# A change to a kernel

A Trainium2 kernel in Tile for eight cores. Each change is traced through the code before it is run; then its result is given, and at the end why.

## The inputs

From the reference program:

~~~python
D_MODEL = 1024
BATCH = 1
SEQ = 512
DEPTH = 1
CHUNK = 64
LEFT_CHUNKS = 8
BAND = (LEFT_CHUNKS + 1) * CHUNK
HEAD_DIM = 64
N_HEADS_A = 8
N_HEADS_B = 8
WIDTH_A = N_HEADS_A * HEAD_DIM
WIDTH_B = N_HEADS_B * HEAD_DIM
MIX_WIDTH = WIDTH_A + WIDTH_B
REL_CLIP = 128
N_REL = 2 * REL_CLIP + 1
SB_BLOCK = 128
MEM_LEN = 256
N_HEADS_MEM = 4
HEAD_DIM_MEM = D_MODEL // N_HEADS_MEM
N_EXPERTS = 32
TOP_K = 4
D_FF = D_MODEL
SWIGLU_LIMIT = 7.0
SWIGLU_ALPHA = 1.702
MOE_BLOCK = 128
LN_EPS = 1e-5
RMS_EPS = 1e-6
DEEPNORM_ALPHA = (2.0 * DEPTH) ** 0.25
DEEPNORM_BETA = (8.0 * DEPTH) ** -0.25
NEG_INF = -1e30
kernel_name = "hybrid_chunked_stickbreaking_memxattn_moe"
_drawn_inputs = setup_float32
def setup_float32(seed: int = 0) -> dict:
    key = jax.random.key(0)
    ks = jax.random.split(key, 20)
    def normal(k, shape, scale):
        return jax.random.normal(k, shape, jnp.float32) * scale
    beta = DEEPNORM_BETA
    x = normal(ks[0], (BATCH, SEQ, D_MODEL), 1.0)
    mem = normal(ks[1], (BATCH, MEM_LEN, D_MODEL), 1.0)
    col_scale = jnp.concatenate([
        jnp.ones((2 * WIDTH_A,), jnp.float32), jnp.full((WIDTH_A,), beta, jnp.float32),
        jnp.ones((2 * WIDTH_B,), jnp.float32), jnp.full((WIDTH_B,), beta, jnp.float32)])
    w_in = normal(ks[2], (DEPTH, D_MODEL, 3 * MIX_WIDTH), D_MODEL ** -0.5) * col_scale
    rel_bias = normal(ks[3], (DEPTH, N_HEADS_A, N_REL), 0.1)
    g_group_a = 1.0 + normal(ks[4], (DEPTH, WIDTH_A), 0.01)
    g_group_b = 1.0 + normal(ks[5], (DEPTH, WIDTH_B), 0.01)
    w_out = normal(ks[6], (DEPTH, MIX_WIDTH, D_MODEL), MIX_WIDTH ** -0.5 * beta)
    w_q_mem = normal(ks[7], (DEPTH, D_MODEL, D_MODEL), D_MODEL ** -0.5)
    kv_scale = jnp.concatenate([jnp.ones((D_MODEL,), jnp.float32), jnp.full((D_MODEL,), beta, jnp.float32)])
    w_kv_mem = normal(ks[8], (DEPTH, D_MODEL, 2 * D_MODEL), D_MODEL ** -0.5) * kv_scale
    w_o_mem = normal(ks[9], (DEPTH, D_MODEL, D_MODEL), D_MODEL ** -0.5 * beta)
    w_router = normal(ks[10], (DEPTH, D_MODEL, N_EXPERTS), D_MODEL ** -0.5)
    b_router = normal(ks[11], (DEPTH, N_EXPERTS), 0.01)
    w_gate_up = normal(ks[12], (DEPTH, N_EXPERTS, D_MODEL, 2 * D_FF), D_MODEL ** -0.5)
    b_gate_up = normal(ks[13], (DEPTH, N_EXPERTS, 2 * D_FF), 0.01)
    w_down = normal(ks[14], (DEPTH, N_EXPERTS, D_FF, D_MODEL), D_FF ** -0.5 * beta)
    b_down = normal(ks[15], (DEPTH, N_EXPERTS, D_MODEL), 0.01)
    ln_g = 1.0 + normal(ks[16], (DEPTH, 3, D_MODEL), 0.01)
    ln_b = normal(ks[17], (DEPTH, 3, D_MODEL), 0.01)
    return {"x": x, "mem": mem, "w_in": w_in, "rel_bias": rel_bias, "g_group_a": g_group_a,
            "g_group_b": g_group_b, "w_out": w_out, "w_q_mem": w_q_mem, "w_kv_mem": w_kv_mem,
            "w_o_mem": w_o_mem, "w_router": w_router, "b_router": b_router, "w_gate_up": w_gate_up,
            "b_gate_up": b_gate_up, "w_down": w_down, "b_down": b_down, "ln_g": ln_g, "ln_b": ln_b}
def setup_float32(seed=0):
    import zlib
    import numpy as np
    out = dict(_drawn_inputs(seed))
    spreads = {}
    factors = {'g_group_a': 7.757, 'g_group_b': 5.345, 'b_router': 3.312, 'b_gate_up': 8.0, 'b_down': 8.0}
    for name, (base, spread) in spreads.items():
        noise = np.random.default_rng([zlib.crc32(name.encode()), seed]).standard_normal(out[name].shape)
        drawn = base * np.exp(spread * noise) if base else spread * noise
        out[name] = jnp.asarray(drawn.astype(out[name].dtype))
    for name, factor in factors.items():
        out[name] = (out[name] * factor).astype(out[name].dtype)
    return out
def setup_inputs():
    return {k: jnp.asarray(v).astype(jnp.bfloat16) for k, v in setup_float32(0).items()}
~~~

## The kernel

This version passes the check below. Parts that the changes do not touch are left out, as marked.

~~~python
import concourse.bass as bass
import concourse.tile as tile
from concourse import mybir
from concourse.dve_ops import TENSOR_MUL_SAT
BF = mybir.dt.bfloat16
F32 = mybir.dt.float32
I32 = mybir.dt.int32
ACTF = mybir.ActivationFunctionType
ALU = mybir.AluOpType
AX = mybir.AxisListType
ENG = mybir.EngineType
GROUPS = [list(range(8))]
ALPHA = 2.0 ** 0.25
NEG = -1e30
def input_shard_spec():
    return {
        "mem": (None, "hbm", None),
        "w_q_mem": (None, None, ("core_a", "core_b")),
        "w_o_mem": (None, ("core_a", "core_b"), None),
        "rel_bias": (None, ("core_a", "core_b", "hbm"), None),
        "w_gate_up": (None, ("core_a", "core_b", "hbm"), None, None),
        "b_gate_up": (None, ("core_a", "core_b", "hbm"), None),
        "w_down": (None, ("core_a", "core_b", "hbm"), None, None),
        "b_down": (None, ("core_a", "core_b", "hbm"), None),
    }
def kernel(tc, ins, outs):
# ... lines 27 to 29 left out
    P = 128
# ... lines 31 to 36 left out
    def ps(shape, dt=F32, name="ps"):
        return psum.tile(shape, dt, name=name, tag="ps")
# ... lines 39 to 44 left out
    def cst(shape, dt, name):
        return const.tile(shape, dt, name=name)
    top.enter_context(tc.manual_schedule(engines={ENG.PE, ENG.DVE, ENG.Activation, ENG.SP}))
    wz = cst([P, 512], BF, "wz")
    nc.vector.memset(wz[:], 0.0)
    def warm(n):
        pw = ps([P, 512], name="pw")
        for _ in range(n):
            nc.tensor.matmul(pw[:], lhsT=wz[:, 0:P], rhs=wz[:], start=True, stop=True)
# ... lines 54 to 63 left out
    x_sb = ap_.tile([P, 4, 1024], BF, name="x_sb")
# ... lines 65 to 67 left out
    wi = ap_.tile([P, 8, 3, 2, 64], BF, name="wi")
    wv = ins["w_in"][0].rearrange("(ko p) (g c) -> p ko g c", p=P, g=6)
    def load_wi(*gs):
        for g in gs:
            nc.sync.dma_start(out=wi[:, :, g % 3, g // 3, :], in_=wv[:, :, g, bass.ds(pid * 64, 64)])
    load_wi(0, 3)
    mem_sb = ap_.tile([P, 1024], BF, name="mem_sb")
    wkv = wring.tile([P, 8, 512], BF, name="wkv", tag="wp")
    wqo = wring.tile([P, 8, 512], BF, name="wqo", tag="wp")
# ... lines 77 to 79 left out
    lng = cst([P, 2, 512], BF, "lng")
    lnb = cst([P, 2, 512], BF, "lnb")
# ... lines 82 to 86 left out
    v_dram = nc.dram_tensor("v_scratch", [640], BF)
    vline = ap_.tile([1, 640], BF, name="vline")
    strip = ap_.tile([P, 512], BF, name="strip")
# ... lines 90 to 123 left out
    qaz = ap_.tile([P, 512], BF, name="qaz")
    qbz = ap_.tile([P, 512], BF, name="qbz")
# ... lines 126 to 156 left out
    iota1 = cst([P, 512], F32, "iota1")
    sel = cst([P, 2, 32], BF, "sel")
    thr = cst([P, 3, 4], F32, "thr")
    bonus = cst([P, 4], F32, "bonus")
    def late_constants():
        nc.gpsimd.iota(iota1[:], [[1, 512]], base=1, channel_multiplier=0, allow_small_or_imprecise_dtypes=True)
        nc.gpsimd.memset(sel[:], 0.0)
        for i in range(3):
            nc.gpsimd.memset(thr[:, i, :], 128.0 * (i + 1))
        for e in range(4):
            nc.gpsimd.memset(bonus[:, e:e + 1], 3.0 - e + (0 if e else 16384.0))
        for jj in range(2):
            sj = sel[:, jj, jj * 16:(jj + 1) * 16]
            for r in range(8):
                nc.gpsimd.affine_select(out=sj, in_=sj, pattern=[[-1, 16]], compare_op=ALU.not_equal, fill=1.0, base=-16 * r, channel_multiplier=1)
    pieces = {}
    order = []
    flying = []
    throttle = [True]
    def stream(dst, src):
        if throttle and len(flying) >= 3:
            nc.values_load_multi_w_load_instructions(flying.pop(0), engines=[ENG.SP], skip_runtime_bounds_check_because="only waits for the load")
        nc.sync.dma_start(out=dst, in_=src)
        flying.append(dst[0:1, 0, 0:2].bitcast(I32))
    wo_v = ins["w_out"][0]
    for h in range(2):
        cs = slice(h * 512, (h + 1) * 512)
        t = wring.tile([P, 8, 512], BF, name="wp", tag="wp")
# ... lines 185 to 198 left out
    def load_next(n):
        for _ in range(n):
            if not queue:
                return
            key = queue.pop(0)
            kind, h = key[0], key[-1]
            e = order[key[1] - 1] if key[1] else 0
            src = ins["w_down" if kind == "d" else "w_gate_up"][0][bass.ds(e, 1)].rearrange("o k c -> (o k) c")
            c0 = h * 512 + (1024 if kind == "u" else 0)
            v = src.rearrange("(k p) c -> p k c", p=P)
            t = wring.tile([P, 8, 512], BF, name="wp", tag="wp")
            pieces[key] = t
            for g in range(2):
                stream(t[:, g * 4:(g + 1) * 4, :], v[:, g * 4:(g + 1) * 4, c0:c0 + 512])
    def hold(ap):
        nc.values_load_multi_w_load_instructions(ap, engines=[ENG.SP], skip_runtime_bounds_check_because="only waits for the data")
    def wcols(k, g):
        return wi[:, k, g].rearrange("p a e -> p (a e)")
    xT = ap_.tile([P, 8, 512], BF, name="xT")
# ... lines 218 to 225 left out
    kab = ap_.tile([P, 512], BF, name="kab")
# ... lines 227 to 235 left out
    nc.scalar.copy(out=kab[:, 256:512], in_=pk[:, 256:512])
    W = [512 - b * P for b in range(4)]
    zs, t1s, t2s, t3s, sps, wts = {}, {}, {}, {}, {}, {}
    ss, nms, pes, sms, pns = {}, {}, {}, {}, {}
    def z_scores(b):
        n = W[b]
        z = zs[b] = ps([P, 512], name="z")
        nc.tensor.matmul(z[:, 0:n], lhsT=kab[:, b * P:(b + 1) * P], rhs=qbz[:, b * P:512], start=True, stop=False)
        nc.tensor.matmul(z[:, 0:P], lhsT=ident[:], rhs=maskb[:], start=False, stop=True)
    def z_min(b):
        t1s[b] = ap_.tile([P, 512], F32, name=f"t1_{b}")
        nc.vector.tensor_scalar(out=t1s[b][:, 0:W[b]], in0=zs[b][:, 0:W[b]], scalar1=40.0, scalar2=None, op0=ALU.min)
    def z_exp(b):
        t2s[b] = t1s[b]
        nc.scalar.activation(out=t2s[b][:, 0:W[b]], in_=t1s[b][:, 0:W[b]], func=ACTF.Exp)
    def z_ln(b):
        t3s[b] = t1s[b]
        nc.scalar.activation(out=t3s[b][:, 0:W[b]], in_=t2s[b][:, 0:W[b]], func=ACTF.Ln, bias=c_one[:])
    def z_sp(b):
        n = W[b]
        sps[b] = ap_.tile([P, 512], BF, name=f"sp{b}")
        nc.vector.tensor_tensor(out=sps[b][:, 0:n], in0=t3s[b][:, 0:n], in1=zs[b][:, 0:n], op=ALU.max)
    def z_sum(b):
        n = W[b]
        for b2 in range(b, -1, -1):
            nc.tensor.matmul(zs[b2][:, W[b2] - n:W[b2]], lhsT=(ltri if b2 == b else nones)[:], rhs=sps[b][:, 0:n], start=False, stop=(b == 3), skip_group_check=True)
    def z_weights(b):
        n = W[b]
        wts[b] = ap_.tile([P, 512], BF, name=f"wt{b}")
        nc.scalar.activation(out=wts[b][:, 0:n], in_=zs[b][:, 0:n], func=ACTF.Exp)
    def a_scores(i):
        n = (i + 1) * P
        s = ss[i] = ps([P, 512], name="s")
        nc.tensor.matmul(s[:, 0:n], lhsT=qaz[:, i * P:(i + 1) * P], rhs=kab[:, 0:n], start=True, stop=False)
        nc.tensor.matmul(s[:, 0:n], lhsT=anti[:], rhs=strip[:, 512 - n:512], start=False, stop=True)
    def a_max(i):
        n = (i + 1) * P
        nms[i] = aw.tile([P, 1], F32, name="nm")
        nc.vector.reduce_max(out=nms[i][:], in_=ss[i][:, 0:n], axis=AX.X, negate=True)
    def a_exp(i):
        n = (i + 1) * P
        pes[i] = aw.tile([P, 512], BF, name="pe")
        sms[i] = aw.tile([P, 1], F32, name="sm")
        nc.scalar.activation(out=pes[i][:, 0:n], in_=ss[i][:, 0:n], func=ACTF.Exp, bias=nms[i][:], accum_out=sms[i][:])
    def a_norm(i):
        n = (i + 1) * P
        ri = aw.tile([P, 1], F32, name="ri")
        nc.vector.reciprocal(out=ri[:], in_=sms[i][:])
        pns[i] = aw.tile([P, 512], BF, name="pn")
        nc.vector.tensor_scalar(out=pns[i][:, 0:n], in0=pes[i][:, 0:n], scalar1=ri[:], scalar2=None, op0=ALU.mult)
    tps, pTs = {}, {}
    def a_turn(i):
        tps[i] = ps([P, 4, P], BF, name="tp")
        for b in range(i + 1):
            nc.tensor.transpose(tps[i][:, b, :], pns[i][:, b * P:(b + 1) * P], ident[:])
    def a_copy(i):
        pTs[i] = aw.tile([P, 4, P], BF, name="pT")
        nc.vector.tensor_copy(out=pTs[i][:, 0:i + 1, :], in_=tps[i][:, 0:i + 1, :])
    def a_out(i):
        for b in range(i + 1):
            nc.tensor.matmul(po[0:64, i * P:(i + 1) * P], lhsT=v_sb[:, b, 0:64], rhs=pTs[i][:, b, :], start=(b == 0), stop=(b == i))
    def b_out(b):
        nc.tensor.matmul(po[64:128, b * P:512], lhsT=v_sb[:, b, 64:128], rhs=wts[b][:, 0:W[b]], start=(b == 0), stop=(b == 3))
    memT = kvp.tile([P, 8, P], BF, name="memT")
    kvT = kvp.tile([P, 4, P], BF, name="kvT")
    wqT = kvp.tile([P, 2, 8, P], BF, name="wqT")
    mn = kvp.tile([P, 2048], BF, name="mn")
    mps = {}
    def mem_turn():
        mps["t"] = ps([P, 8, P], BF)
        for k in range(8):
            nc.tensor.transpose(mps["t"][:, k, :], mem_sb[:, k * P:(k + 1) * P], ident[:])
    def wq_turn(e):
        mps["q", e] = ps([P, 8, P], BF)
        for k in range(8):
            nc.tensor.transpose(mps["q", e][:, k, :], wq[:, k, e * P:(e + 1) * P], ident[:])
    def mem_kv(i):
        if i == 0:
            mps["kv"] = ps([P, 4, P])
        for k in range(8):
            nc.tensor.matmul(mps["kv"][:, i, :], lhsT=wkv[:, k, i * P:(i + 1) * P], rhs=memT[:, k, :], start=(k == 0), stop=(k == 7))
    def mem_m(h):
        mps["m", h] = ps([P, 4, P])
        for k in range(4):
            for e in range(2):
                nc.tensor.matmul(mps["m", h][:, k, :], lhsT=wqT[:, e, h * 4 + k, :], rhs=kvT[:, e, :], start=(e == 0), stop=(e == 1))
    def mem_n(h):
        mps["n", h] = ps([P, 512])
        for e in range(2):
            nc.tensor.matmul(mps["n", h][:], lhsT=kvT[:, 2 + e, :], rhs=wo[:, e, h * 512:(h + 1) * 512], start=(e == 0), stop=(e == 1))
# ... lines 326 to 330 left out
    v_sb = ap_.tile([P, 4, P], BF, name="v_sb")
# ... lines 332 to 348 left out
    nc.scalar.copy(out=v_sb[:], in_=pv[:])
    nc.scalar.copy(out=memT[:], in_=mps["t"][:])
# ... lines 351 to 375 left out
    a_exp(1)
    nc.vector.tensor_copy(out=wqT[:, 1], in_=mps["q", 1][:])
    a_out(3)
    mem_kv(1)
# ... lines 380 to 388 left out
    a_exp(0)
    nc.scalar.copy(out=kvT[:], in_=mps["kv"][:])
    a_turn(1)
    a_out(2)
# ... lines 393 to 398 left out
    oT = kvp.tile([P, 8, 64], F32, name="oT")
# ... lines 400 to 402 left out
    for h in range(2):
        mem_n(h)
    for h, eng in enumerate((nc.scalar.mul, nc.vector.tensor_scalar)):
        o, i = mn[:, h * 512:(h + 1) * 512], mps["m", h][:].rearrange("p k c -> p (k c)")
        if h:
            nc.vector.tensor_scalar(out=o, in0=i, scalar1=1.0 / 16, scalar2=None, op0=ALU.mult)
        else:
            nc.scalar.mul(o, i, 1.0 / 16)
    nc.scalar.copy(out=mn[:, 1024:1536], in_=mps["n", 0][:])
    nc.vector.tensor_copy(out=mn[:, 1536:2048], in_=mps["n", 1][:])
    orx = kvp.tile([P, 8, 64], F32, name="orx")
    MN = [wring.tile([P, 8, 512], BF, name="mnx", tag="wp") for _ in range(4)]
    cs1 = ExitStack()
    cc1 = cs1.enter_context(tc.collective(replica_groups=GROUPS, shared_outs=[orx[:]] + [t[:] for t in MN], sems=3))
    inc_o = cc1.remote_dma_broadcast_einops(orx[:], oT[:], remote_sem=cc1.sems[1], rearrange="R p S f -> S p R f")
    inc_mn = []
    for g in range(2):
        inc_mn.append(sum(cc1.remote_dma_broadcast_einops(MN[i][:], mn[:, i * 512:(i + 1) * 512], remote_sem=cc1.sems[2 * g], repeat="R p f -> S p R f") for i in (2 * g, 2 * g + 1)))
    load_next(1)
    for i in range(4):
        hold(mn[0:1, i * 512:i * 512 + 2].bitcast(I32))
    load_next(4)
    late_constants()
    gT = cst([P, 8], F32, "gT")
    meta = cst([P, 4, 32], F32, "meta")
    bguf, bdnf, pos1, g4f = meta[:, :, 0:16], meta[:, :, 16:24], meta[:, :, 24:28], meta[:, :, 28:32]
    pms_ = ps([P, P], BF)
    nc.tensor.transpose(pms_[:, 0:96], mrow[:], ident[0:96, 0:96])
    nc.tensor.transpose(pms_[:, 96:104], grow[:], ident[0:8, 0:8])
    bgv = pms_[:, 0:64].rearrange("p (e f) -> p e f", e=4)
    nc.vector.tensor_copy(out=gT[:], in_=pms_[:, 96:104])
    nc.vector.tensor_copy(out=bdnf, in_=pms_[:, 64:96].rearrange("p (e f) -> p e f", e=4))
    nc.vector.tensor_copy(out=meta[:, :, 0:8], in_=bgv[:, :, 0:8])
    nc.vector.tensor_scalar(out=meta[:, :, 8:16], in0=bgv[:, :, 8:16], scalar1=7.0, scalar2=None, op0=ALU.add)
    wr_f = cst([P, 8, 32], F32, "wr_f")
    nc.gpsimd.tensor_copy(out=wr_f[:], in_=wr_b[:])
    att.close()
    row = ExitStack()
    rp = row.enter_context(tc.sbuf_pool(name="row", bufs=1))
    rw = row.enter_context(tc.sbuf_pool(name="roww", bufs=2))
    def residual(terms):
        acc = [ps([P, 256], name="acc") for _ in range(2)]
        for c in range(2):
            for i, (m, res) in enumerate(terms):
                nc.tensor.matmul(acc[c][:], lhsT=m[:], rhs=res[:, c * 256:(c + 1) * 256], start=(i == 0), stop=False, skip_group_check=True)
        return acc
    def rows_mm(acc, lhs, name):
        for k in range(8):
            for c in range(2):
                for h in range(2):
                    nc.tensor.matmul(acc[c][h * 64:(h + 1) * 64, :], lhsT=lhs(k), rhs=pieces[(name, h)][:, k, c * 256:(c + 1) * 256], start=False, stop=(k == 7), skip_group_check=True)
    cc1.wait_inc(cc1.sems[1], inc_o, acquire=[orx[:]])
    sq = rp.tile([P, 8, 64], BF, name="sq")
    nc.scalar.activation(out=sq[:, 0:4, :], in_=orx[:, 0:4, :], func=ACTF.Square)
    nc.vector.tensor_tensor(out=sq[:, 4:8, :], in0=orx[:, 4:8, :], in1=orx[:, 4:8, :], op=ALU.mult)
    og = rp.tile([P, 8, 64], F32, name="og")
    nc.vector.tensor_tensor(out=og[:], in0=orx[:], in1=gT[:].unsqueeze(2).broadcast_to([P, 8, 64]), op=ALU.mult)
    pms = ps([P, 64])
    for h in range(8):
        nc.tensor.matmul(pms[:], lhsT=bones[:], rhs=sq[:, h, :], start=(h == 0), stop=(h == 7))
    acc1 = residual([(alpha_hi, xres), (alpha_lo, xres)])
    rstd = rp.tile([P, 64], F32, name="rstd")
    lnr = rp.tile([P, 64], F32, name="lnr")
    nc.scalar.activation(out=lnr[:], in_=pms[:], func=ACTF.Ln, bias=c_rms[:])
    nc.scalar.activation(out=rstd[:], in_=lnr[:], func=ACTF.Exp, scale=-0.5)
    on = rp.tile([P, 8, 64], BF, name="on")
    nc.vector.tensor_tensor(out=on[:], in0=og[:], in1=rstd[:].unsqueeze(1).broadcast_to([P, 8, 64]), op=ALU.mult)
    def layer_norm(acc, l, outs_):
        st = rw.tile([P, 2, 2], F32, name="st")
        rsq = rw.tile([P, 2, 256], BF, name="rsq")
        for c in range(2):
            nc.scalar.activation(out=rsq[:, c], in_=acc[c][:], func=ACTF.Square, accum_out=st[:, c, 1:2])
            nc.vector.reduce_sum(out=st[:, 1 - c, 0:1], in_=acc[1 - c][:], axis=AX.X)
        pm = ps([P, 2])
        for c in range(2):
            nc.tensor.matmul(pm[:], lhsT=pairm[:], rhs=st[:, c, :], start=(c == 0), stop=(c == 1))
        warm(8)
        m2 = rw.tile([P, 2], F32, name="m2")
        nc.vector.tensor_copy(out=m2[:], in_=pm[:])
        nv = rw.tile([P, 1], F32, name="nv")
        nc.vector.tensor_scalar(out=nv[:], in0=m2[:, 0:1], scalar1=m2[:, 0:1], scalar2=1e-5, op0=ALU.mult, op1=ALU.subtract)
        rs = rw.tile([P, 1], F32, name="rs")
        ls = rw.tile([P, 1], F32, name="ls")
        nc.scalar.activation(out=ls[:], in_=nv[:], func=ACTF.Ln, scale=-1.0, bias=m2[:, 1:2])
        nc.scalar.activation(out=rs[:], in_=ls[:], func=ACTF.Exp, scale=-0.5)
        t = rw.tile([P, 512], F32, name="t")
        for c in range(2):
            cs = slice(c * 256, (c + 1) * 256)
            nc.vector.scalar_tensor_tensor(out=t[:, cs], in0=acc[c][:], scalar=m2[:, 0:1], in1=lng[:, l, cs], op0=ALU.subtract, op1=ALU.mult)
        for o in outs_:
            nc.vector.scalar_tensor_tensor(out=o, in0=t[:], scalar=rs[:], in1=lnb[:, l, :], op0=ALU.mult, op1=ALU.add)
    warm(4)
    for g in range(2):
        cc1.wait_inc(cc1.sems[2 * g], inc_mn[g], acquire=[t[:] for t in MN[2 * g:2 * g + 2]])
    cs1.close()
    rows_mm(acc1, lambda k: on[:, k, :], "wout")
    warm(5)
    x1 = rp.tile([P, 512], F32, name="x1")
    x1b = rp.tile([P, 512], BF, name="x1b")
    layer_norm(acc1, 0, [x1b[:], x1[:]])
    pt = ps([P, 4, P], BF)
    for k in range(4):
        nc.tensor.transpose(pt[:, k, :], x1b[:, k * P:(k + 1) * P], ident[:])
    x1T = rp.tile([P, 4, 2, 64], BF, name="x1T")
    nc.vector.tensor_copy(out=x1T[:].rearrange("p k h t -> p k (h t)"), in_=pt[:])
    pss = [ps([P, 256], name="pss") for _ in range(2)]
    for hl in range(2):
        for k in range(8):
            for hh in range(2):
                c = hh * 4 + hl * 2
                nc.tensor.matmul(pss[hl][hh * 64:(hh + 1) * 64, :], lhsT=x1T[:, k % 4, k // 4, :], rhs=MN[k // 4][:, c:c + 2, (k % 4) * P:(k % 4 + 1) * P], start=(k == 0), stop=(k == 7))
    acc2 = residual([(identa, x1)])
    nm2 = rp.tile([P, 2], F32, name="nm2")
    pme = rp.tile([P, 2, 256], BF, name="pme")
    sm2 = rp.tile([P, 2], F32, name="sm2")
    ri2 = rp.tile([P, 2], F32, name="ri2")
    pmn = rp.tile([P, 2, 256], BF, name="pmn")
    for hl in range(2):
        nc.vector.reduce_max(out=nm2[:, hl:hl + 1], in_=pss[hl][:], axis=AX.X, negate=True)
    for hl in range(2):
        nc.scalar.activation(out=pme[:, hl, :], in_=pss[hl][:], func=ACTF.Exp, bias=nm2[:, hl:hl + 1], accum_out=sm2[:, hl:hl + 1])
        nc.vector.reciprocal(out=ri2[:, hl:hl + 1], in_=sm2[:, hl:hl + 1])
        nc.vector.tensor_scalar(out=pmn[:, hl, :], in0=pme[:, hl, :], scalar1=ri2[:, hl:hl + 1], scalar2=None, op0=ALU.mult)
    ptm = ps([P, 4, P], BF)
    for c in range(4):
        nc.tensor.transpose(ptm[:, c, :], pmn[:, c // 2, (c % 2) * P:(c % 2 + 1) * P], ident[:])
    pmT = rp.tile([P, 4, P], BF, name="pmT")
    nc.vector.tensor_copy(out=pmT[:], in_=ptm[:])
    warm(3)
    for h in range(2):
        pieces[("vwo", h)] = MN[2 + h]
    rows_mm(acc2, lambda k: pmT[:, k % 4, k // 4 * 64:(k // 4 + 1) * 64], "vwo")
    warm(5)
    x2 = keep.tile([P, 512], F32, name="x2")
    msg = keep.tile([P, 512], BF, name="msg")
    gmsg = keep.tile([64, 32], BF, name="gmsg")
    layer_norm(acc2, 1, [x2[:], msg[:]])
    ev0 = keep.tile([P, 4, 512], BF, name="ev0")
    ev1 = keep.tile([P, 4, 512], BF, name="ev1")
    evg = keep.tile([P, 4, 32], BF, name="evg")
    ptx = [ps([P, 2, P], F32, name="ptx") for _ in range(2)]
    for k in range(4):
        nc.tensor.transpose(ptx[k // 2][:, k % 2, :], x2[:, k * P:(k + 1) * P], identf[:])
    x2T = rp.tile([P, 4, 2, 64], F32, name="x2T")
    nc.vector.tensor_copy(out=x2T[:, 0:2].rearrange("p k h t -> p k (h t)"), in_=ptx[0][:])
    nc.scalar.copy(out=x2T[:, 2:4].rearrange("p k h t -> p k (h t)"), in_=ptx[1][:])
    plg = ps([64, 32])
    for c in range(8):
        nc.tensor.matmul(plg[:], lhsT=x2T[:, c % 4, c // 4, :], rhs=wr_f[:, c, :], start=(c == 0), stop=(c == 7))
    lg = rp.tile([64, 32], F32, name="lg")
    nc.vector.tensor_tensor(out=lg[:], in0=br[:], in1=plg[:], op=ALU.add)
    warm(14)
    m8 = rp.tile([64, 8], F32, name="m8")
    nc.vector.max(out=m8[:], in_=lg[:])
    nmx = rp.tile([64, 1], F32, name="nmx")
    nc.vector.tensor_scalar(out=nmx[:], in0=m8[:, 0:1], scalar1=-1.0, scalar2=None, op0=ALU.mult)
    el = rp.tile([64, 32], F32, name="el")
    nc.scalar.activation(out=el[:], in_=lg[:], func=ACTF.Exp, bias=nmx[:])
    gs = rp.tile([64, 32], F32, name="gs")
    gsum = rp.tile([64, 1], F32, name="gsum")
    nc.vector.scalar_tensor_tensor(out=gs[:], in0=lg[:], scalar=m8[:, 3:4], in1=el[:], op0=ALU.is_ge, op1=ALU.mult, accum_out=gsum[:])
    gri = rp.tile([64, 1], F32, name="gri")
    nc.vector.reciprocal(out=gri[:], in_=gsum[:])
    nc.vector.tensor_scalar(out=gmsg[:], in0=gs[:], scalar1=gri[:], scalar2=None, op0=ALU.mult)
    wsilu = rp.tile([1, 1], F32, name="wsilu")
    nc.scalar.activation(out=wsilu[:], in_=el[0:1, 0:1], func=ACTF.Silu)
    with tc.collective(replica_groups=GROUPS, shared_outs=[ev0[:], ev1[:], evg[:]], sems=1) as cc:
        i1 = cc.remote_dma_broadcast_einops(ev0[:], msg[0:64, :], remote_sem=cc.sems[0], repeat="R (j q) f -> S (R q) j f", sizes={"j": 4})
        i2 = cc.remote_dma_broadcast_einops(ev1[:], msg[64:128, :], remote_sem=cc.sems[0], repeat="R (j q) f -> S (R q) j f", sizes={"j": 4})
        i3 = cc.remote_dma_broadcast_einops(evg[:], gmsg[:], remote_sem=cc.sems[0], repeat="R (j q) f -> S (R q) j f", sizes={"j": 4})
        cc.wait_inc(cc.sems[0], i1 + i2 + i3, acquire=[ev0[:], ev1[:], evg[:]])
    hold(evg[0:1, 0, 0:2].bitcast(I32))
    throttle.clear()
    load_next(1)
    row.close()
    kvs.close()
    moe = ExitStack()
    mp = moe.enter_context(tc.sbuf_pool(name="moe", bufs=1))
    rw = mp
    SM = [mp.tile([P, 4, 512], BF, name=f"S{i}") for i in range(2)] * 2
    GT = [mp.tile([P, 4, 512], BF, name=f"GT{i}") for i in range(2)]
    yS = [mp.tile([P, 4, 1024], BF, name=f"yS{i}") for i in range(2)]
    xg = mp.tile([P, 8, 512], BF, name="xg", tag="A")
    hT = mp.tile([P, 8, 512], BF, name="hT", tag="B")
    yT = mp.tile([P, 8, 512], BF, name="yT")
    sg = [mp.tile([P, 512], BF, name=f"sg{i}") for i in range(2)]
    up = [mp.tile([P, 512], BF, name=f"up{i}") for i in range(2)]
    gl = [mp.tile([P, 512], BF, name=f"gl{i}") for i in range(2)]
    u0 = [mp.tile([P, 512], BF, name=f"u0{i}") for i in range(2)]
    acc = [mp.tile([P, 4, 512], BF, name=f"accm{h}") for h in range(2)]
    keys, srt = mp.tile([P, 8], F32, name="keys"), mp.tile([P, 8], F32, name="srt")
    nc.vector.memset(keys[:, 4:8], -1.0)
    nc.vector.memset(SM[0][:], 0.0)
    nc.gpsimd.memset(SM[1][:], 0.0)
    for t in GT:
        nc.gpsimd.memset(t[:, 1:4, :], 0.0)
    nc.gpsimd.memset(yT[:], 0.0)
    mk = mp.tile([P, 4, 4], BF, name="mk")
    nc.vector.tensor_scalar(out=mk[:], in0=evg[:, :, bass.ds(pid * 4, 4)].rearrange("p j e -> p e j"), scalar1=0.0, scalar2=None, op0=ALU.is_gt)
    nc.vector.tensor_copy(out=g4f, in_=evg[:, :, bass.ds(pid * 4, 4)].rearrange("p j e -> p e j"))
    dg = mp.tile([P, 4, 4, P], BF, name="dg")
    pn_ = ps([P, 4])
    for j in range(4):
        nc.tensor.matmul(pn_[:], lhsT=onesb[:], rhs=mk[:, :, j], start=(j == 0), stop=(j == 3))
    ppf = ps([P, 4, 4])
    for j in range(4):
        nc.tensor.matmul(ppf[:, :, j], lhsT=utri[:], rhs=mk[:, :, j], start=True, stop=(j == 0))
        for j2 in range(j):
            nc.tensor.matmul(ppf[:, :, j], lhsT=onesb[:], rhs=mk[:, :, j2], start=False, stop=(j2 == j - 1))
    nreg0 = mp.tile([P, 1], I32, name="nreg0")
    nc.vector.tensor_scalar(out=nreg0[:], in0=pn_[:, 0:1], scalar1=1.0, scalar2=None, op0=ALU.max)
    ki, pi = mp.tile([P, 4], I32, name="ki"), mp.tile([P, 4], I32, name="pi")
    nreg = mp.tile([P, 16], I32, name="nreg")
    nc.vector.scalar_tensor_tensor(out=keys[:, 0:4], in0=pn_[:], scalar=4.0, in1=bonus[:], op0=ALU.mult, op1=ALU.add)
    nc.vector.max(out=srt[:], in_=keys[:])
    nc.vector.tensor_copy(out=ki[:], in_=srt[:, 0:4])
    nc.vector.tensor_scalar(out=pi[:], in0=ki[:], scalar1=3, scalar2=3, op0=ALU.bitwise_and, op1=ALU.bitwise_xor)
    nc.vector.scalar_tensor_tensor(out=pos1, in0=ppf[:], scalar=1.0, in1=mk[:], op0=ALU.add, op1=ALU.mult)
    fl = mp.tile([P, 3, 4], F32, name="fl")
    def expert_regs(engines):
        return nc.values_load_multi_w_load_instructions(pi[0:1, 1:4], engines=engines, min_val=0, max_val=3, skip_runtime_bounds_check_because="two bits of an index")[1]
    order.extend(expert_regs([ENG.SP]))
    load_next(6)
    def sort_experts():
        nc.vector.tensor_scalar(out=ki[:], in0=ki[:], scalar1=2, scalar2=1023, op0=ALU.arith_shift_right, op1=ALU.bitwise_and)
        nc.vector.tensor_scalar(out=nreg[:, 0:4], in0=ki[:], scalar1=1, scalar2=None, op0=ALU.max)
        for i, r in enumerate(expert_regs([ENG.DVE])):
            nc.vector.tensor_copy(out=sm_[:, i + 1:i + 2, :], in_=meta[:, bass.ds(r, 1), :])
        nc.vector.tensor_tensor(out=fl[:], in0=ki[:].unsqueeze(1).broadcast_to([P, 3, 4]), in1=thr[:], op=ALU.is_gt)
        nc.vector.tensor_scalar(out=nreg[:, 4:16], in0=fl[:].rearrange("p s e -> p (s e)"), scalar1=127.0, scalar2=1.0, op0=ALU.mult, op1=ALU.add)
    sm_ = mp.tile([P, 4, 32], F32, name="sm_")
    nc.vector.tensor_copy(out=sm_[:, 0, :], in_=meta[:, 0, :])
    bguf, bdnf, pos1, g4f = sm_[:, :, 0:16], sm_[:, :, 16:24], sm_[:, :, 24:28], sm_[:, :, 28:32]
    engs = {ENG.PE: nc.tensor, ENG.DVE: nc.vector, ENG.Activation: nc.scalar}
    shp = {}
    def load_shapes(eng, src, keys_):
        _, vals = nc.values_load_multi_w_load_instructions(
            src, engines=[eng], min_val=1, max_val=512,
            skip_runtime_bounds_check_because="a count of 512 tokens clamped to at least 1, or 1 + 127 * {0, 1}")
        for s in sorted(set(s for _, s in keys_)):
            es = [(e, v) for (e, s_), v in zip(keys_, vals) if s_ == s]
            for fam in ((0,) if s == 0 else ((1, 2) if eng == ENG.PE else (2,))):
                n0 = len([1 for k in shp if k[0] == eng])
                regs = [engs[eng].shape_register(n0 + i) for i in range(len(es))]
                engs[eng].move_shape(regs, [[(1, v), (128, 4)] if fam == 2 else [(1, v)] for _, v in es])
                for r, (e, _) in zip(regs, es):
                    shp[(eng, e, s, fam)] = r
    def dyn(ap, eng, e, s, fam):
        return ap.shape_from_register(shp[(eng, e, s, fam)])
    D = lambda ap, e, s=0, fam=0: dyn(ap, ENG.DVE, e, s, fam)
    A = lambda ap, e, s=0, fam=0: dyn(ap, ENG.Activation, e, s, fam)
    T = lambda ap, e, s=0, fam=0: dyn(ap, ENG.PE, e, s, fam)
    for eng in (ENG.DVE, ENG.PE, ENG.Activation):
        load_shapes(eng, nreg0[0:1, :], [(0, 0)])
    def one_hot(e):
        for j in range(4):
            nc.vector.tensor_scalar(out=D(SM[e][:, j, :], e), in0=D(iota1[:], e), scalar1=pos1[:, e, j:j + 1], scalar2=None, op0=ALU.is_equal)
    def gather(e):
        for c in range(8):
            pg = ps([P, 512], name="pg")
            src_t = ev0 if c < 4 else ev1
            for j in range(4):
                nc.tensor.matmul(T(pg[:], e), lhsT=src_t[:, j, (c % 4) * P:(c % 4 + 1) * P], rhs=T(SM[e][:, j, :], e), start=(j == 0), stop=(j == 3))
            if c % 2 == 0:
                nc.vector.tensor_copy(out=D(xg[:, c, :], e), in_=D(pg[:], e))
            else:
                nc.scalar.activation(out=A(xg[:, c, :], e), in_=A(pg[:], e), func=ACTF.Copy)
    def gate_up(e, hooks=()):
        def finish(f):
            i = f % 2
            nc.vector.tensor_scalar(out=D(up[i][:], e), in0=D(u0[i][:], e), scalar1=14.0, scalar2=6.0, op0=ALU.min, op1=ALU.subtract)
            nc.vector.custom_op(TENSOR_MUL_SAT, out=D(hT[:, f, :], e), in0=D(sg[i][:], e), in1=D(up[i][:], e), s0=3e38, s1=-3e38)
        for f in range(8):
            pgt = ps([P, 512], name="pgt")
            put = ps([P, 512], name="put")
            fs = slice((f % 4) * P, (f % 4 + 1) * P)
            for c in range(8):
                nc.tensor.matmul(T(pgt[:], e), lhsT=pieces[("g", e, f // 4)][:, c, fs], rhs=T(xg[:, c, :], e), start=(c == 0), stop=(c == 7))
            for c in range(8):
                nc.tensor.matmul(T(put[:], e), lhsT=pieces[("u", e, f // 4)][:, c, fs], rhs=T(xg[:, c, :], e), start=(c == 0), stop=(c == 7))
            i = f % 2
            nc.vector.tensor_scalar(out=D(gl[i][:], e), in0=D(pgt[:], e), scalar1=bguf[:, e, f:f + 1], scalar2=7.0, op0=ALU.add, op1=ALU.min)
            nc.scalar.activation(out=A(sg[i][:], e), in_=A(gl[i][:], e), func=ACTF.Silu, scale=1.702)
            nc.scalar.activation(out=A(u0[i][:], e), in_=A(put[:], e), func=ACTF.Relu, bias=bguf[:, e, 8 + f:9 + f])
            if f:
                finish(f - 1)
            if f == 3:
                load_next(2)
            if f < len(hooks):
                hooks[f]()
        finish(7)
        load_next(2)
    def gate_diag(e):
        for j in range(4):
            nc.gpsimd.tensor_scalar(out=dg[:, e, j, :], in0=ident[:], scalar1=g4f[:, e, j:j + 1], scalar2=None, op0=ALU.mult)
    def slots(e):
        for s in range(4):
            pb = ps([P, 4, P], name="pb")
            for j in range(4):
                o, r = pb[:, j, :], dg[:, e, j, :]
                if s:
                    o, r = T(o, e, s, 1), T(r, e, s, 1)
                nc.tensor.matmul(o, lhsT=SM[e][:, j, s * P:(s + 1) * P], rhs=r, start=True, stop=True)
            o, r = GT[e % 2][:, s, :], pb[:].rearrange("p j t -> p (j t)")
            if s:
                o, r = D(o, e, s, 2), D(r, e, s, 2)
            nc.vector.tensor_copy(out=o, in_=r)
    def down(e, hf):
        for c in range(hf * 4, hf * 4 + 4):
            pd = ps([P, 512], name="pd")
            for f in range(8):
                nc.tensor.matmul(T(pd[:], e), lhsT=pieces[("d", e, hf)][:, f, (c % 4) * P:(c % 4 + 1) * P], rhs=T(hT[:, f, :], e), start=(f == 0), stop=(f == 7))
            if c % 2 == 0:
                nc.vector.tensor_scalar(out=D(yT[:, c, :], e), in0=D(pd[:], e), scalar1=1.0 / 1.702, scalar2=bdnf[:, e, c:c + 1], op0=ALU.mult, op1=ALU.add)
            else:
                nc.scalar.activation(out=A(yT[:, c, :], e), in_=A(pd[:], e), func=ACTF.Identity, scale=1.0 / 1.702, bias=bdnf[:, e, c:c + 1])
        load_next(1)
    def turn(e, hf):
        for s in range(4):
            pyt = ps([P, 4, P], F32, name="pyt")
            for c in range(4):
                o, r = pyt[:, c, :], ident[:]
                if s:
                    o, r = T(o, e, s, 1), T(r, e, s, 1)
                nc.tensor.matmul(o, lhsT=yT[:, hf * 4 + c, s * P:(s + 1) * P], rhs=r, start=True, stop=True)
            o, r = yS[e % 2][:, s, hf * 512:(hf + 1) * 512], pyt[:].rearrange("p c t -> p (c t)")
            if (s + hf) % 2:
                if s:
                    o, r = A(o, e, s, 2), A(r, e, s, 2)
                nc.scalar.activation(out=o, in_=r, func=ACTF.Copy)
            else:
                if s:
                    o, r = D(o, e, s, 2), D(r, e, s, 2)
                nc.vector.tensor_copy(out=o, in_=r)
    def back(pc, ee, j, hf, start, stop):
        hs = slice(hf * 512, (hf + 1) * 512)
        js = slice(j * P, (j + 1) * P)
        for s in range(4):
            o, r = pc[:], yS[ee % 2][:, s, hs]
            if s:
                o, r = T(o, ee, s, 2), T(r, ee, s, 2)
            nc.tensor.matmul(o, lhsT=GT[ee % 2][:, s, js], rhs=r, start=(start and s == 0), stop=(stop and s == 3))
    def combine01(j):
        for hf in range(2):
            pc = ps([P, 512], name="pc")
            back(pc, 0, j, hf, True, False)
            back(pc, 1, j, hf, False, True)
            nc.scalar.copy(out=acc[hf][:, j, :], in_=pc[:])
    def combine(dst, e, j):
        for hf in range(2):
            pc = ps([P, 512], name="pc")
            back(pc, e, j, hf, True, True)
            o = dst[:, j, hf * 512:(hf + 1) * 512]
            if hf:
                nc.scalar.copy(out=o, in_=pc[:])
            else:
                nc.vector.tensor_copy(out=o, in_=pc[:])
    def both(fn, *a):
        for hf in range(2):
            fn(*a, hf)
    counts = (nreg[0:1, 1:4], [(1, 0), (2, 0), (3, 0)])
    tiles = (nreg[0:1, 4:16], [(e, s) for s in range(1, 4) for e in range(4)])
    def clear(t):
        nc.gpsimd.memset(t, 0.0)
    one_hot(0)
    gather(0)
    sort_experts()
    load_shapes(ENG.DVE, *counts)
    one_hot(1)
    for e in range(4):
        gate_diag(e)
    gate_up(0)
    for eng in (ENG.PE, ENG.Activation):
        load_shapes(eng, *counts)
    gather(1)
    for eng in (ENG.DVE, ENG.PE, ENG.Activation):
        load_shapes(eng, *tiles)
    both(down, 0)
    def slots01():
        slots(0)
        clear(SM[2][:])
        slots(1)
        clear(SM[3][:])
    gate_up(1, [lambda: both(turn, 0), slots01, lambda: None, lambda: None, lambda: one_hot(2)])
    gather(2)
    both(down, 1)
    gate_up(2, [lambda: both(turn, 1)] + [lambda j=j: combine01(j) for j in range(4)] + [lambda: one_hot(3)])
    for t in GT:
        clear(t[:, 1:4, :])
    gather(3)
    both(down, 2)
    def late(shape, name):
        return wring.tile(shape, BF, name=name, tag="wp")
    acc2 = late([P, 4, 1024], "acc2")
    gate_up(3, [lambda: both(turn, 2), lambda: slots(2)] + [lambda j=j: combine(acc2, 2, j) for j in range(4)] + [lambda: slots(3)])
    rvA = late([P, 4, 1024], "rvA")
    rvC = late([P, 4, 1024], "rvC")
# ... lines 800 to 803 left out
    def sums(a, rv, stop):
        for q in range(4):
            for jj in range(2):
                nc.tensor.matmul(pfs[a][q * 32:(q + 1) * 32, :], lhsT=sel[:, jj, :], rhs=rv[:, a * 2 + jj, q * 256:(q + 1) * 256], start=False, stop=(stop and jj == 1), skip_group_check=True)
    l3 = [[mp.tile([P, n], F32, name=f"l3_{a}{i}") for i, n in enumerate([2, 2, 1, 1, 1])] for a in range(2)]
    t_ = [mp.tile([P, 256], F32, name=f"t_{a}") for a in range(2)]
    jk = [mp.tile([P, 256], BF, name=f"jk_{a}") for a in range(2)]
    fo = [mp.tile([P, 256], BF, name=f"fo_{a}") for a in range(2)]
    def last_square(a):
        nc.scalar.activation(out=jk[a][:], in_=pfs[a][:], func=ACTF.Square, accum_out=l3[a][0][:, 1:2])
    def last_sum(a):
        nc.vector.reduce_sum(out=l3[a][0][:, 0:1], in_=pfs[a][:], axis=AX.X)
    def last_scale(a):
        st_, m2_, nv_, ls_, rs_ = l3[a]
        pm = ps([P, 2])
        nc.tensor.matmul(pm[:], lhsT=pairl[:], rhs=st_[:], start=True, stop=True)
        nc.vector.tensor_copy(out=m2_[:], in_=pm[:])
        nc.vector.tensor_scalar(out=nv_[:], in0=m2_[:, 0:1], scalar1=m2_[:, 0:1], scalar2=1e-5, op0=ALU.mult, op1=ALU.subtract)
        nc.scalar.activation(out=ls_[:], in_=nv_[:], func=ACTF.Ln, scale=-1.0, bias=m2_[:, 1:2])
        nc.scalar.activation(out=rs_[:], in_=ls_[:], func=ACTF.Exp, scale=-0.5)
        nc.vector.scalar_tensor_tensor(out=t_[a][:], in0=pfs[a][:], scalar=m2_[:, 0:1], in1=lng2[:], op0=ALU.subtract, op1=ALU.mult)
    def last_out(cc, a):
        nc.vector.scalar_tensor_tensor(out=fo[a][:], in0=t_[a][:], scalar=l3[a][4][:], in1=lnb2[:], op0=ALU.mult, op1=ALU.add)
        return sum(cc.remote_dma_broadcast_einops(osb[:, a, :, q, :], fo[a][q * 32:(q + 1) * 32, :], remote_sem=cc.sems[3 + a], repeat="R (j q) f -> S (R q) j f", sizes={"j": 2}) for q in range(4))
    with tc.collective(replica_groups=GROUPS, shared_outs=[rvA[:], rvC[:], rvB[:], osb[:]], sems=5) as cc:
# ... lines 829 to 833 left out
        def last_residual(a, qs):
            for q in qs:
                o = q // 2 * 64 + a * 32
                nc.tensor.matmul(pfs[a][q * 32:(q + 1) * 32, :], lhsT=identa[:, o:o + 32], rhs=x2[:, q % 2 * 256:(q % 2 + 1) * 256], start=True, stop=False, skip_group_check=True)
# ... lines 838 to 874 left out
~~~

## The check

Each version is built for the chip and then run in the instruction-level simulator with its race detector on. The run must end, and the outputs must be finite and agree with the reference within bounds. A version can fail by a data race, a semaphore race, a deadlock, NaN or inf, wrong values, a read of memory that it has not written, or a refusal by the build. The simulator fills memory that was never written with NaN and refuses most reads of bytes that still belong to an earlier tile. Tile gives a tile its slot at its first write; tiles of one tag take their slots in the order in which the code first writes them, while other ready work may be reordered; a deadlock over slots is found when the kernel is built.

## Change 1, to the kernel above

~~~diff
--- before.py
+++ after.py
@@ -408,8 +408,8 @@
             nc.vector.tensor_scalar(out=o, in0=i, scalar1=1.0 / 16, scalar2=None, op0=ALU.mult)
         else:
             nc.scalar.mul(o, i, 1.0 / 16)
-    nc.scalar.copy(out=mn[:, 1024:1536], in_=mps["n", 0][:])
-    nc.vector.tensor_copy(out=mn[:, 1536:2048], in_=mps["n", 1][:])
+    for h in range(2):
+        nc.scalar.copy(out=mn[:, 1024 + h * 512:1536 + h * 512], in_=mps["n", h][:])
     orx = kvp.tile([P, 8, 64], F32, name="orx")
     MN = [wring.tile([P, 8, 512], BF, name="mnx", tag="wp") for _ in range(4)]
     cs1 = ExitStack()
@@ -418,7 +418,6 @@
     inc_mn = []
     for g in range(2):
         inc_mn.append(sum(cc1.remote_dma_broadcast_einops(MN[i][:], mn[:, i * 512:(i + 1) * 512], remote_sem=cc1.sems[2 * g], repeat="R p f -> S p R f") for i in (2 * g, 2 * g + 1)))
-    load_next(1)
     for i in range(4):
         hold(mn[0:1, i * 512:i * 512 + 2].bitcast(I32))
     load_next(4)
@@ -431,26 +430,24 @@
     nc.tensor.transpose(pms_[:, 96:104], grow[:], ident[0:8, 0:8])
     bgv = pms_[:, 0:64].rearrange("p (e f) -> p e f", e=4)
     nc.vector.tensor_copy(out=gT[:], in_=pms_[:, 96:104])
-    nc.vector.tensor_copy(out=bdnf, in_=pms_[:, 64:96].rearrange("p (e f) -> p e f", e=4))
-    nc.vector.tensor_copy(out=meta[:, :, 0:8], in_=bgv[:, :, 0:8])
-    nc.vector.tensor_scalar(out=meta[:, :, 8:16], in0=bgv[:, :, 8:16], scalar1=7.0, scalar2=None, op0=ALU.add)
     wr_f = cst([P, 8, 32], F32, "wr_f")
     nc.gpsimd.tensor_copy(out=wr_f[:], in_=wr_b[:])
     att.close()
     row = ExitStack()
     rp = row.enter_context(tc.sbuf_pool(name="row", bufs=1))
     rw = row.enter_context(tc.sbuf_pool(name="roww", bufs=2))
+    CS = [slice(0, 384), slice(384, 512)]
     def residual(terms):
-        acc = [ps([P, 256], name="acc") for _ in range(2)]
+        acc = [ps([P, c.stop - c.start], name="acc") for c in CS]
         for c in range(2):
             for i, (m, res) in enumerate(terms):
-                nc.tensor.matmul(acc[c][:], lhsT=m[:], rhs=res[:, c * 256:(c + 1) * 256], start=(i == 0), stop=False, skip_group_check=True)
+                nc.tensor.matmul(acc[c][:], lhsT=m[:], rhs=res[:, CS[c]], start=(i == 0), stop=False, skip_group_check=True)
         return acc
     def rows_mm(acc, lhs, name):
-        for k in range(8):
-            for c in range(2):
+        for c in range(2):
+            for k in range(8):
                 for h in range(2):
-                    nc.tensor.matmul(acc[c][h * 64:(h + 1) * 64, :], lhsT=lhs(k), rhs=pieces[(name, h)][:, k, c * 256:(c + 1) * 256], start=False, stop=(k == 7), skip_group_check=True)
+                    nc.tensor.matmul(acc[c][h * 64:(h + 1) * 64, :], lhsT=lhs(k), rhs=pieces[(name, h)][:, k, CS[c]], start=False, stop=(k == 7), skip_group_check=True)
     cc1.wait_inc(cc1.sems[1], inc_o, acquire=[orx[:]])
     sq = rp.tile([P, 8, 64], BF, name="sq")
     nc.scalar.activation(out=sq[:, 0:4, :], in_=orx[:, 0:4, :], func=ACTF.Square)
@@ -467,12 +464,15 @@
     nc.scalar.activation(out=rstd[:], in_=lnr[:], func=ACTF.Exp, scale=-0.5)
     on = rp.tile([P, 8, 64], BF, name="on")
     nc.vector.tensor_tensor(out=on[:], in0=og[:], in1=rstd[:].unsqueeze(1).broadcast_to([P, 8, 64]), op=ALU.mult)
-    def layer_norm(acc, l, outs_):
+    nc.vector.tensor_copy(out=bdnf, in_=pms_[:, 64:96].rearrange("p (e f) -> p e f", e=4))
+    nc.vector.tensor_copy(out=meta[:, :, 0:8], in_=bgv[:, :, 0:8])
+    nc.vector.tensor_scalar(out=meta[:, :, 8:16], in0=bgv[:, :, 8:16], scalar1=7.0, scalar2=None, op0=ALU.add)
+    def layer_norm(acc, l):
         st = rw.tile([P, 2, 2], F32, name="st")
-        rsq = rw.tile([P, 2, 256], BF, name="rsq")
+        rsq = rw.tile([P, 512], BF, name="rsq")
         for c in range(2):
-            nc.scalar.activation(out=rsq[:, c], in_=acc[c][:], func=ACTF.Square, accum_out=st[:, c, 1:2])
-            nc.vector.reduce_sum(out=st[:, 1 - c, 0:1], in_=acc[1 - c][:], axis=AX.X)
+            nc.scalar.activation(out=rsq[:, CS[c]], in_=acc[c][:], func=ACTF.Square, accum_out=st[:, c, 1:2])
+            nc.vector.reduce_sum(out=st[:, c, 0:1], in_=acc[c][:], axis=AX.X)
         pm = ps([P, 2])
         for c in range(2):
             nc.tensor.matmul(pm[:], lhsT=pairm[:], rhs=st[:, c, :], start=(c == 0), stop=(c == 1))
@@ -487,24 +487,27 @@
         nc.scalar.activation(out=rs[:], in_=ls[:], func=ACTF.Exp, scale=-0.5)
         t = rw.tile([P, 512], F32, name="t")
         for c in range(2):
-            cs = slice(c * 256, (c + 1) * 256)
-            nc.vector.scalar_tensor_tensor(out=t[:, cs], in0=acc[c][:], scalar=m2[:, 0:1], in1=lng[:, l, cs], op0=ALU.subtract, op1=ALU.mult)
-        for o in outs_:
-            nc.vector.scalar_tensor_tensor(out=o, in0=t[:], scalar=rs[:], in1=lnb[:, l, :], op0=ALU.mult, op1=ALU.add)
+            nc.vector.scalar_tensor_tensor(out=t[:, CS[c]], in0=acc[c][:], scalar=m2[:, 0:1], in1=lng[:, l, CS[c]], op0=ALU.subtract, op1=ALU.mult)
+        def emit(o, cs):
+            nc.vector.scalar_tensor_tensor(out=o[:, cs], in0=t[:, cs], scalar=rs[:], in1=lnb[:, l, cs], op0=ALU.mult, op1=ALU.add)
+        return emit
     warm(4)
     for g in range(2):
         cc1.wait_inc(cc1.sems[2 * g], inc_mn[g], acquire=[t[:] for t in MN[2 * g:2 * g + 2]])
     cs1.close()
     rows_mm(acc1, lambda k: on[:, k, :], "wout")
-    warm(5)
+    warm(2)
     x1 = rp.tile([P, 512], F32, name="x1")
     x1b = rp.tile([P, 512], BF, name="x1b")
-    layer_norm(acc1, 0, [x1b[:], x1[:]])
+    emit = layer_norm(acc1, 0)
+    for c in range(2):
+        emit(x1b, slice(c * 256, (c + 1) * 256))
     pt = ps([P, 4, P], BF)
     for k in range(4):
         nc.tensor.transpose(pt[:, k, :], x1b[:, k * P:(k + 1) * P], ident[:])
     x1T = rp.tile([P, 4, 2, 64], BF, name="x1T")
     nc.vector.tensor_copy(out=x1T[:].rearrange("p k h t -> p k (h t)"), in_=pt[:])
+    emit(x1, slice(0, 512))
     pss = [ps([P, 256], name="pss") for _ in range(2)]
     for hl in range(2):
         for k in range(8):
@@ -532,11 +535,13 @@
     for h in range(2):
         pieces[("vwo", h)] = MN[2 + h]
     rows_mm(acc2, lambda k: pmT[:, k % 4, k // 4 * 64:(k // 4 + 1) * 64], "vwo")
-    warm(5)
+    warm(2)
     x2 = keep.tile([P, 512], F32, name="x2")
     msg = keep.tile([P, 512], BF, name="msg")
     gmsg = keep.tile([64, 32], BF, name="gmsg")
-    layer_norm(acc2, 1, [x2[:], msg[:]])
+    emit = layer_norm(acc2, 1)
+    for c in range(2):
+        emit(x2, slice(c * 256, (c + 1) * 256))
     ev0 = keep.tile([P, 4, 512], BF, name="ev0")
     ev1 = keep.tile([P, 4, 512], BF, name="ev1")
     evg = keep.tile([P, 4, 32], BF, name="evg")
@@ -545,6 +550,7 @@
         nc.tensor.transpose(ptx[k // 2][:, k % 2, :], x2[:, k * P:(k + 1) * P], identf[:])
     x2T = rp.tile([P, 4, 2, 64], F32, name="x2T")
     nc.vector.tensor_copy(out=x2T[:, 0:2].rearrange("p k h t -> p k (h t)"), in_=ptx[0][:])
+    emit(msg, slice(0, 512))
     nc.scalar.copy(out=x2T[:, 2:4].rearrange("p k h t -> p k (h t)"), in_=ptx[1][:])
     plg = ps([64, 32])
     for c in range(8):
@@ -573,7 +579,7 @@
         cc.wait_inc(cc.sems[0], i1 + i2 + i3, acquire=[ev0[:], ev1[:], evg[:]])
     hold(evg[0:1, 0, 0:2].bitcast(I32))
     throttle.clear()
-    load_next(1)
+    load_next(2)
     row.close()
     kvs.close()
     moe = ExitStack()
@@ -611,27 +617,27 @@
             nc.tensor.matmul(ppf[:, :, j], lhsT=onesb[:], rhs=mk[:, :, j2], start=False, stop=(j2 == j - 1))
     nreg0 = mp.tile([P, 1], I32, name="nreg0")
     nc.vector.tensor_scalar(out=nreg0[:], in0=pn_[:, 0:1], scalar1=1.0, scalar2=None, op0=ALU.max)
+    nc.vector.scalar_tensor_tensor(out=pos1, in0=ppf[:], scalar=1.0, in1=mk[:], op0=ALU.add, op1=ALU.mult)
     ki, pi = mp.tile([P, 4], I32, name="ki"), mp.tile([P, 4], I32, name="pi")
     nreg = mp.tile([P, 16], I32, name="nreg")
-    nc.vector.scalar_tensor_tensor(out=keys[:, 0:4], in0=pn_[:], scalar=4.0, in1=bonus[:], op0=ALU.mult, op1=ALU.add)
-    nc.vector.max(out=srt[:], in_=keys[:])
-    nc.vector.tensor_copy(out=ki[:], in_=srt[:, 0:4])
-    nc.vector.tensor_scalar(out=pi[:], in0=ki[:], scalar1=3, scalar2=3, op0=ALU.bitwise_and, op1=ALU.bitwise_xor)
-    nc.vector.scalar_tensor_tensor(out=pos1, in0=ppf[:], scalar=1.0, in1=mk[:], op0=ALU.add, op1=ALU.mult)
     fl = mp.tile([P, 3, 4], F32, name="fl")
     def expert_regs(engines):
         return nc.values_load_multi_w_load_instructions(pi[0:1, 1:4], engines=engines, min_val=0, max_val=3, skip_runtime_bounds_check_because="two bits of an index")[1]
-    order.extend(expert_regs([ENG.SP]))
-    load_next(6)
+    def rank_experts():
+        nc.vector.scalar_tensor_tensor(out=keys[:, 0:4], in0=pn_[:], scalar=4.0, in1=bonus[:], op0=ALU.mult, op1=ALU.add)
+        nc.vector.max(out=srt[:], in_=keys[:])
+        nc.vector.tensor_copy(out=ki[:], in_=srt[:, 0:4])
+        nc.vector.tensor_scalar(out=pi[:], in0=ki[:], scalar1=3, scalar2=3, op0=ALU.bitwise_and, op1=ALU.bitwise_xor)
+        order.extend(expert_regs([ENG.SP]))
+        load_next(6)
     def sort_experts():
         nc.vector.tensor_scalar(out=ki[:], in0=ki[:], scalar1=2, scalar2=1023, op0=ALU.arith_shift_right, op1=ALU.bitwise_and)
         nc.vector.tensor_scalar(out=nreg[:, 0:4], in0=ki[:], scalar1=1, scalar2=None, op0=ALU.max)
-        for i, r in enumerate(expert_regs([ENG.DVE])):
-            nc.vector.tensor_copy(out=sm_[:, i + 1:i + 2, :], in_=meta[:, bass.ds(r, 1), :])
+        for i, r in enumerate(expert_regs([ENG.Activation])):
+            nc.scalar.copy(out=sm_[:, i + 1:i + 2, :], in_=meta[:, bass.ds(r, 1), :])
         nc.vector.tensor_tensor(out=fl[:], in0=ki[:].unsqueeze(1).broadcast_to([P, 3, 4]), in1=thr[:], op=ALU.is_gt)
         nc.vector.tensor_scalar(out=nreg[:, 4:16], in0=fl[:].rearrange("p s e -> p (s e)"), scalar1=127.0, scalar2=1.0, op0=ALU.mult, op1=ALU.add)
     sm_ = mp.tile([P, 4, 32], F32, name="sm_")
-    nc.vector.tensor_copy(out=sm_[:, 0, :], in_=meta[:, 0, :])
     bguf, bdnf, pos1, g4f = sm_[:, :, 0:16], sm_[:, :, 16:24], sm_[:, :, 24:28], sm_[:, :, 28:32]
     engs = {ENG.PE: nc.tensor, ENG.DVE: nc.vector, ENG.Activation: nc.scalar}
     shp = {}
@@ -654,9 +660,10 @@
     T = lambda ap, e, s=0, fam=0: dyn(ap, ENG.PE, e, s, fam)
     for eng in (ENG.DVE, ENG.PE, ENG.Activation):
         load_shapes(eng, nreg0[0:1, :], [(0, 0)])
-    def one_hot(e):
-        for j in range(4):
-            nc.vector.tensor_scalar(out=D(SM[e][:, j, :], e), in0=D(iota1[:], e), scalar1=pos1[:, e, j:j + 1], scalar2=None, op0=ALU.is_equal)
+    def one_hot(e, js=range(4)):
+        for j in js:
+            pos = meta[:, 0, 24 + j:25 + j] if e == 0 else pos1[:, e, j:j + 1]
+            nc.vector.tensor_scalar(out=D(SM[e][:, j, :], e), in0=D(iota1[:], e), scalar1=pos, scalar2=None, op0=ALU.is_equal)
     def gather(e):
         for c in range(8):
             pg = ps([P, 512], name="pg")
@@ -765,13 +772,14 @@
     def clear(t):
         nc.gpsimd.memset(t, 0.0)
     one_hot(0)
+    nc.scalar.copy(out=sm_[:, 0, :], in_=meta[:, 0, :])
+    rank_experts()
     gather(0)
     sort_experts()
     load_shapes(ENG.DVE, *counts)
-    one_hot(1)
     for e in range(4):
         gate_diag(e)
-    gate_up(0)
+    gate_up(0, [lambda: None, lambda: one_hot(1, [0]), lambda: one_hot(1, [1]), lambda: one_hot(1, [2]), lambda: one_hot(1, [3])])
     for eng in (ENG.PE, ENG.Activation):
         load_shapes(eng, *counts)
     gather(1)
~~~

### Trace

1. The hunks, in order:
- `mn[:, 1536:2048]` moves from a DVE copy to an ACT copy.
- `load_next(1)` before the holds is dropped, and `load_next(1)` after `throttle.clear()` becomes `load_next(2)` (tag "wp", SP queue).
- Three reads of PSUM tile `pms_` move below `on`.
- `CS` splits the 512 columns 384/128 in `residual`, `rows_mm` and `layer_norm`; the `rows_mm` loop order changes.
- `layer_norm` returns `emit`; `x1`, `x1b`, `x2` and `msg` are written through it, `x1` and `msg` later than before. `warm(5)` becomes `warm(2)`.
- `pos1` is written earlier. The ranking goes into `rank_experts`, called after `one_hot(0)`.
- The copies into `sm_` move from DVE to ACT. `one_hot(0)` reads `meta`.
- `one_hot(1)` is spread over hooks of `gate_up(0)`.

2. The `mn` copies. h=0 gives 1024:1536 from `mps["n", 0]`; h=1 gives 1536:2048 from `mps["n", 1]`. All of `mn` is still written before the broadcasts and holds. ACT may read PSUM and write bf16 to SBUF.

3. Does the load count still match the queue? Up to the ranking the old calls are 1+4+1 = 6, and the new ones 0+4+2 = 6; then 6 in both. `order` is indexed only when `key[1]` is nonzero. The lines that fill the queue are left out, but the same six keys come before `order.extend`, so no index is met earlier than before. `load_next(6)` still follows `order.extend` inside `rank_experts`.

4. Can the dropped load make a cycle over slots? First writes of tag "wp" remain MN0..MN3, then pieces 1, 2, ... in the same order. SP now meets holds on `mn` first; these wait only for local ACT and DVE copies, none of which waits for a piece. In `stream`, the `flying.pop(0)` reads that `load_next` makes still come after the MN broadcasts, as they did. The fifth piece is requested later, when no more tiles are live than in the old sequence. With `throttle` empty, `load_next(2)` issues its four DMAs without pops; Tile's slot dependencies still guard them. No new edge runs from an earlier consumer to a later load.

5. Is `pms_` alive at the moved reads? It sits in the `psum` pool, not in what `att.close()` ends. Its producers, the transposes of `mrow` and `grow`, stay before the close. Between producer and last read come `pms` and the two `acc1` tiles. That makes four printed tiles of tag "ps"; the pool's count is on a left-out line, but the old MoE code already runs more tiles at a time (`pgt` and `put` for successive f, besides others). None of the moved copies waits for a later "ps" tile: DVE only has to pass the wait for `orx`, its half of `sq`, `og` and `on`, and `on` needs `pms` and `acc1`'s predecessors on PE. Remote senders issued their `orx` broadcasts earlier. `bdnf` and `bgv` still name `meta` and `pms_` here, since the rebinding to `sm_` is much later.

6. The 384/128 split. `acc[0]` is 384 fp32 = 1536 bytes, `acc[1]` is 128 fp32 = 512 bytes: each fits a 2 KiB bank, and PSUM tiles are padded to a bank. `residual` with i=0 uses `start=True` over all 128 partitions and the full width of each tile, so every later `start=False` adds. `rows_mm` at c=0, k=0, h=0 writes partitions 0:64, columns 0:384 from `[:, 0, 0:384]`; a middle trip c=0, k=7, h=1 writes 64:128; the last c=1, k=7, h=1 uses 384:512. Eight k terms reach each half. The sum over k is independent of loop order, and no `start` falls between. The fp32 moving operand `x1[:, 0:384]` is within the 128×512 limit that the Trainium skill's TensorE page gives for all dtypes.

7. Statistics. `st[:, c, 1:2]` is the square sum of `acc[c]` and `st[:, c, 0:1]` its plain sum; before, the second was written as index 1-c from `acc[1-c]`, the same pairing. The two `pm` matmuls add both c, so unequal widths do not alter the total. All four `st` entries are written.

8. Do ACT and DVE now collide in one bank? For c=0 both read `acc[0]`, for c=1 both read `acc[1]`. The Trainium skill's PSUM page says that even two reads in one bank and quadrant collide, when unsynchronised. Here Tile inserts the semaphores: same-bank accesses by two engines within a tensor are serialised, ACT then DVE in code order. `manual_schedule` is applied in the printed code to `last_square` and `last_sum` too, but the closing fact is the tracking of same-bank pairs. The cost is time, with no cycle, because DVE's wait is on an earlier ACT instruction.

9. `emit`. It captures `t`, `rs` and `l` of its own call. The x1b halves 0:256 and 256:512 cover the four transposes' slices 0:128 to 384:512. `emit(x1, slice(0, 512))` comes before `residual([(identa, x1)])` and before the second `layer_norm`. `t` and `rs` live in `roww`, open until `row.close()`, with `bufs=2` for two calls. `x2` is written before its transposes; `msg` before the collective that sends it. Both have all 512 columns.

10. Ranking. `nreg0`, then `pos1` into `meta[:, :, 24:28]`, both before `pos1` is rebound. `keys` reads `pn_` later; between them no "ps" tile is taken, because `load_shapes` and `one_hot` take none and `gather(0)` follows. `pi` is formed from `ki` before `sort_experts` shifts `ki` in place, both on DVE.

11. Does `one_hot(0)` find its bytes? `meta[:, 0, 24 + j:25 + j]` is `pos1[:, 0, j]` of the old naming, j=0..3 giving columns 24..27. `scalar_tensor_tensor` on `ppf` wrote them. The other calls read `sm_` through the rebound `pos1`.

12. Who fills `sm_`? Row 0 by `nc.scalar.copy` from `meta[:, 0, :]`, whose columns 0:32 are all written: 0:8, 8:16, 16:24, 24:28, 28:32. Rows 1 to 3 by ACT with registers loaded on ACT from `pi[0:1, 1:4]`; the register engine and the copying engine agree. Readers come after in code: `gate_diag` on GpSimd, `one_hot(1)` on DVE, `bguf` on DVE and ACT. These are tracked dependencies. The copy is fp32 to fp32, and positions up to 512 are exact. No later write of `meta` threatens the indexed reads.

13. Could ACT and DVE block each other there? ACT: row 0 copy, four odd `gather(0)` copies, `pi` load, three copies. DVE: `one_hot(0)`, ranking, four even copies, sort. ACT waits for earlier DVE work; DVE's `one_hot(1)` waits for earlier ACT work. No wait points forward.

14. The hooks. f=0 does nothing; f=1..4 write `SM[1]` planes j=0..3. `load_shapes(ENG.DVE, *counts)` precedes, so key (DVE, 1, 0, 0) exists. `gather(1)` reads `SM[1]` after `gate_up(0)`. GpSimd's memset of `SM[1]` is a tracked earlier write. `slots(1)` is later still.

15. No suspicion survives. The riskiest new access is the register-indexed ACT read `meta[:, bass.ds(r, 1), :]` into `sm_`; it closes on `expert_regs([ENG.Activation])`, together with `meta` being fully written. Left-out lines could still hold a caller of the changed helpers, though the printed callers all match. The forecast is a pass.

Verdict before the run: it passes the check (chance of passing: 87 in 100).

### Result

The version passed the check.

## Why change 1 passed

A near version read memory that it had not written, or went out of bounds:

~~~text
concourse.bass_interp.WorkerFailure: Worker process crashed during simulation: 1 (exit code 1), 2 (exit code 1), 6 (exit code 1), 7 (exit code 1), 8 (exit code 1)
Worker 1 raised RuntimeError: Attempt to read data for sbuf tensor mn_357 (id: 54) accessed memory that's uninitialized
(The other workers' errors are in this exception's `raised`, and on stderr.)
~~~

From that version to this one:

~~~diff
--- before.py
+++ after.py
@@ -409,5 +409,6 @@
         else:
             nc.scalar.mul(o, i, 1.0 / 16)
-    nc.scalar.copy(out=mn[:, 1024:1536], in_=mps["n", 0][:])
+    for h in range(2):
+        nc.scalar.copy(out=mn[:, 1024 + h * 512:1536 + h * 512], in_=mps["n", h][:])
     orx = kvp.tile([P, 8, 64], F32, name="orx")
     MN = [wring.tile([P, 8, 512], BF, name="mnx", tag="wp") for _ in range(4)]
@@ -454,5 +455,4 @@
     og = rp.tile([P, 8, 64], F32, name="og")
     nc.vector.tensor_tensor(out=og[:], in0=orx[:], in1=gT[:].unsqueeze(2).broadcast_to([P, 8, 64]), op=ALU.mult)
-    nc.vector.tensor_copy(out=mn[:, 1536:2048], in_=mps["n", 1][:])
     pms = ps([P, 64])
     for h in range(8):
~~~

The break nearest to hand was the last quarter of `mn`. `cc1.remote_dma_broadcast_einops(MN[i][:], mn[:, i * 512:(i + 1) * 512], ...)` for i=3 sends columns 1536:2048, and `hold(mn[0:1, i * 512:i * 512 + 2].bitcast(I32))` reads 1536:1538.

The changed loop `nc.scalar.copy(out=mn[:, 1024 + h * 512:1536 + h * 512], in_=mps["n", h][:])` writes those columns at h=1, ahead of both readers. Columns 0:1024 come from the `1.0 / 16` loop and 1024:1536 from h=0, so all 2048 are filled first.

The near version had the DVE copy into `mn[:, 1536:2048]` after `og`, behind both readers. Dependencies come from tile access history in the traced order, so a later writer cannot make an earlier reader wait. The message, `sbuf tensor mn_357` with "accessed memory that's uninitialized", fits that moved line. It names no reading instruction; the i=3 send or hold is likely.

The rule comes from the code order and the message: the simulator refuses most reads of SBUF bytes that nothing has written yet, those of the i=3 send and hold among them. In the starting kernel the DVE copy stood before `orx`, which protected the same readers. What a chip would send in the near version is not run.

The trace in hindsight. The forecast was right. Step 2 decided it: "All of `mn` is still written before the broadcasts and holds" is exactly the condition that the near version broke. No step that the verdict rests on is found false. The last sentence of step 4 is too wide: on the SP queue the first piece now comes behind the four holds on `mn`, and the fifth behind `hold(evg[0:1, 0, 0:2].bitcast(I32))`, so new edges do run from earlier consumers to later loads, though none of them closes a cycle. Step 15 ranked the indexed `meta` read riskiest, while the only failure shown lay in the `mn` copy that step 2 had closed. Steps 3 and 5 touched left-out lines (how the queue is filled, the count of the "ps" pool). The pass settles the slot doubts of steps 4 and 5, since a deadlock over slots is found when the kernel is built, and the ACT/DVE order of step 13. Nothing shown says that the simulator models a PSUM bank collision, so step 8 still rests on Tile's ordering of same-bank accesses.

To carry over. When an on-chip copy that fills one part of a buffer is moved or changes engine, list every send and hold that reads the whole buffer, and check that each column range is written earlier in the code than its first reader.
